# A change to a kernel

A Trainium2 kernel in Tile. Each change is traced through the code before it is run; then its result is given, and at the end why.

## The inputs

From the reference program:

~~~python
D_MODEL = 1024
BATCH = 1
SEQ = 512
DEPTH = 2
GROUP_WIDTH = D_MODEL // 4
D_MIX = 4 * GROUP_WIDTH
EPS = 1e-6
GLA_HEADS = 4
GLA_DK = GROUP_WIDTH // (2 * GLA_HEADS)
GLA_DV = GROUP_WIDTH // GLA_HEADS
GLA_GATE_RANK = 16
GLA_GATE_NORM = 16.0
GLA_CHUNK = 64
DIFF_HEADS = 4
DIFF_DH = GROUP_WIDTH // (2 * DIFF_HEADS)
DIFF_DV = 2 * DIFF_DH
DIFF_BLOCK = 128
ROPE_THETA = 10000.0
S5_CH = 16
S5_GROUPS = GROUP_WIDTH // S5_CH
S5_STATE = 64
LRU_WIDTH = GROUP_WIDTH
LRU_BLOCKS = 4
LRU_BLOCK = LRU_WIDTH // LRU_BLOCKS
LRU_CONV = 4
LRU_C = 8.0
D_FF = 4 * D_MODEL
SPLITS = (GLA_HEADS * GLA_DK, GLA_HEADS * GLA_DK, GLA_HEADS * GLA_DV, GLA_GATE_RANK, GLA_HEADS * GLA_DV,
          DIFF_HEADS * 2 * DIFF_DH, DIFF_HEADS * 2 * DIFF_DH, DIFF_HEADS * DIFF_DV,
          GROUP_WIDTH,
          LRU_WIDTH, LRU_WIDTH)
D_IN = sum(SPLITS)
kernel_name = "hybrid_parallel_gla_diff_s5_rglru"
_first_inputs = setup_inputs
_narrow_inputs = setup_inputs
~~~

The reference program's inputs, by name, type and shape:

~~~text
x: float32 [1, 512, 1024]
ln_mix_pre: float32 [2, 1024]
ln_mix_post: float32 [2, 1024]
ln_ffn_pre: float32 [2, 1024]
ln_ffn_post: float32 [2, 1024]
w_in: float32 [2, 1024, 2320]
w_out: float32 [2, 1024, 1024]
gla_w_gate: float32 [2, 16, 128]
gla_b_gate: float32 [2, 128]
gla_norm: float32 [2, 64]
diff_lq1: float32 [2, 32]
diff_lk1: float32 [2, 32]
diff_lq2: float32 [2, 32]
diff_lk2: float32 [2, 32]
diff_norm: float32 [2, 64]
s5_log_step: float32 [2, 16]
s5_a_re: float32 [2, 16, 64]
s5_a_im: float32 [2, 16, 64]
s5_b_re: float32 [2, 16, 64, 16]
s5_b_im: float32 [2, 16, 64, 16]
s5_c_re: float32 [2, 16, 16, 64]
s5_c_im: float32 [2, 16, 16, 64]
s5_d: float32 [2, 256]
s5_w_glu: float32 [2, 256, 256]
s5_b_glu: float32 [2, 256]
lru_conv_w: float32 [2, 4, 256]
lru_conv_b: float32 [2, 256]
lru_w_a: float32 [2, 4, 64, 64]
lru_b_a: float32 [2, 256]
lru_w_x: float32 [2, 4, 64, 64]
lru_b_x: float32 [2, 256]
lru_lambda: float32 [2, 256]
ffn_w1: float32 [2, 1024, 4096]
ffn_w2: float32 [2, 4096, 1024]
~~~

## The kernel

This version passes the check below. Parts that the changes do not touch are left out, as marked.

~~~python
import math
from contextlib import ExitStack
import numpy as np
import concourse.bass as bass
import concourse.tile as tile
from concourse import mybir
from concourse._compat import with_exitstack
F32 = mybir.dt.float32
F32R = mybir.dt.float32r
BF16 = mybir.dt.bfloat16
I32 = mybir.dt.int32
AF = mybir.ActivationFunctionType
# ... lines 13 to 15 left out
P = 128
T = 512
# ... lines 18 to 22 left out
        return E.tiny.tile([P, n], F32, tag=f"{tag}{s}", name=f"{tag}{s}")
# ... lines 24 to 45 left out
        return E.tiny.tile([P, n], F32, tag=f"{tag}{s}", name=f"{tag}{s}")
# ... lines 47 to 80 left out
C_ID, C_COS, C_SIN, C_CM, C_GM, C_GI, C_BO, C_N = 0, 128, 640, 1152, 1280, 1408, 1536, 1544
def host_consts():
# ... lines 83 to 85 left out
    ang = (np.arange(T, dtype=np.float32)[:, None] * inv[None, :]).astype(np.float32)
    p = np.arange(P)
    sgn = np.where((p % 32) < 16, -1.0, 1.0)
    c[:, C_COS:C_COS + T] = np.cos(ang.astype(np.float64)).astype(np.float32).T[p % 16]
    c[:, C_SIN:C_SIN + T] = np.sin(ang.astype(np.float64)).astype(np.float32).T[p % 16] * sgn[:, None]
# ... lines 91 to 101 left out
def hybrid_trunk(ctx, tc, I, out, consts):
    nc = tc.nc
    E = Env()
    E.nc, E.tc = nc, tc
    v, act, pool, pe, sync = nc.vector, nc.scalar, nc.gpsimd, nc.tensor, nc.sync
    cp = ctx.enter_context(tc.tile_pool(name="cp", bufs=1))
    wp = ctx.enter_context(tc.tile_pool(name="wp", bufs=1))
    sp = ctx.enter_context(tc.tile_pool(name="sp", bufs=1))
    E.tiny = ctx.enter_context(tc.tile_pool(name="tiny", bufs=1))
    psg = ctx.enter_context(tc.tile_pool(name="psg", bufs=1, space=PSUM))
    E.psm = ctx.enter_context(tc.tile_pool(name="psm", bufs=4, space=PSUM))
    uid = [0]
# ... lines 114 to 134 stand in the diff
        pool.memset(t[:, 0:P], 0.0)
    def add_rows(key, ap, rows, width, col=0, st=0):
        sync.dma_start(stage[st][fill[st]:fill[st] + rows, col:col + width], ap)
        PVI[key] = st * P + fill[st]
        fill[st] += rows
    for k in ("ln_mix_pre", "ln_mix_post", "ln_ffn_pre", "ln_ffn_post"):
# ... lines 141 to 145 left out
    for k in ("gla_norm", "diff_norm"):
        sync.dma_start(stage[0][fill[0]:fill[0] + 2, 0:64], I[k])
        add_rows(k, I[k], 2, 64, col=64)
    for k in ("s5_a_re", "s5_a_im"):
        add_rows(k, I[k].rearrange("l (j g) s -> (l j) (g s)", g=2), 16, P, st=1)
    for k in ("diff_lq1", "diff_lk1", "diff_lq2", "diff_lk2"):
        add_rows(k, I[k], 2, 32, st=1)
    lsx = cp.tile([P, 16], F32, name="lsx")
    pool.memset(lsx, 0.0)
    sync.dma_start(lsx[0:2, :], I["s5_log_step"].rearrange("l (j g) -> g (l j)", g=2))
    sync.dma_start(C[:, P:], consts[:, P:])
    ident = C[:, C_ID:C_ID + P]
    E.ident = ident
    specs = []
    def add_w(ap, kc, c0):
        specs.append(ap[kc * P:(kc + 4) * P, c0:c0 + 256].rearrange("(k p) c -> p k c", p=P))
# ... lines 162 to 164 left out
    def w_load(upto):
        while pos[0] <= min(upto, len(specs) - 1):
            i = pos[0]
            raws[i] = wp.tile([P, 4, 256], F32, tag="raw", name=f"raw{i}", bufs=NRAW)
            sync.dma_start(raws[i], specs[i])
            pos[0] += 1
    def w_split(upto):
        while pos[1] <= min(upto, len(specs) - 1):
            i = pos[1]
            w_load(i)
            h = wp.tile([P, 4, 256], F32R, tag="wh", name=f"wh{i}", bufs=NSPL)
            lo = wp.tile([P, 4, 256], F32R, tag="wl", name=f"wl{i}", bufs=NSPL)
            act.copy(h, raws[i])
            v.tensor_tensor(lo, raws[i], h.bitcast(F32), ALU.subtract)
            splits[i] = (h, lo)
            del raws[i]
            pos[1] += 1
    def w_get(i):
        w_split(i + 1)
        w_load(i + NRAW)
        return splits[i]
    def mm3(ps, wh, wl, xh, xl, first, last):
        pe.matmul(ps, wh, xh, start=first, stop=False)
        pe.matmul(ps, wh, xl, start=False, stop=False)
        pe.matmul(ps, wl, xh, start=False, stop=last)
    def gemm_T(wids, xs, consume, korder=False, m0=0):
        ps = {}
# ... lines 192 to 194 left out
        for kh in range(2):
            if korder and kh == 0:
                W = [w_get(w[kh]) for w in wids]
                for k in range(4):
                    for ct in range(len(wids)):
                        for mm in range(2):
                            cs = slice(mm * P, mm * P + P)
# ... lines 202 to 204 left out
            else:
                for ct in range(len(wids)):
                    W = w_get(wids[ct][kh])
                    for mm in range(2):
                        for k in range(4):
                            cs = slice(mm * P, mm * P + P)
# ... lines 211 to 216 left out
    def gemm_tok(wids, xs, consume):
        W = [w_get(wids[0]), w_get(wids[1])]
        for b2 in range(2):
            ps = pg()
            for bb in range(2):
                b = 2 * b2 + bb
                o = ps[:, bb * 256:bb * 256 + 256]
                ts_ = slice(b * P, b * P + P)
                for kk in range(8):
                    h, lo = W[kk // 4]
                    k = kk % 4
                    pe.matmul(o, xs[kk][0][:, ts_], h[:, k, :], start=kk == 0, stop=False)
                    pe.matmul(o, xs[kk][1][:, ts_], h[:, k, :], start=False, stop=False)
# ... lines 230 to 237 stand in the diff
        else:
            act.activation(h, src, AF.Copy, scale=scale)
            v.scalar_tensor_tensor(lo, src, scale, h.bitcast(F32), ALU.mult, ALU.subtract)
        return h, lo
# ... lines 242 to 254 left out
    class SumSq:
        def __init__(self):
            self.acc = None
        def add(self, src):
            sq = w2("sq")
            act.activation(sq, src, AF.Square)
            if self.acc is None:
                self.acc = sq
            else:
                v.tensor_tensor(self.acc, self.acc, sq, ALU.add)
        def tok(self):
            ps = psm()
            for b in range(4):
                pe.matmul(ps[:, b:b + 1], self.acc[:, b * P:b * P + P], C[:, C_BO + 6:C_BO + 7],
                          start=True, stop=True)
            return ps[:, 0:4]
    def bcast_tok(col4):
        ps = psm()
        for b in range(4):
            pe.matmul(ps[:, b * P:b * P + P], col4[:, b:b + 1].to_broadcast([P, P]), ident,
                      start=True, stop=True)
        return ps
    PV = cp.tile([P, 2 * P], F32, name="PV")
    for s in range(2):
        ps = psm()
        pe.transpose(ps[:, 0:P], stage[s][:, 0:P], ident)
        act.copy(PV[:, s * P:s * P + P], ps[:, 0:P])
    def pv(key, l, n, c=0, w=1):
        i = PVI[key] + l * n + c
        return PV[:, i:i + w]
    ps_ls = psm()
    pe.matmul(ps_ls[:, 0:16], C[:, C_GI:C_GI + P], lsx, start=True, stop=True)
    ls_sb = cp.tile([P, 16], F32, name="ls_sb")
    v.tensor_copy(ls_sb, ps_ls[:, 0:16])
    cmask = cp.tile([P, P], BF16, name="cmask")
    identb = cp.tile([P, P], BF16, name="identb")
    gmask = cp.tile([P, P], mybir.dt.uint8, name="gmask")
    rst = cp.tile([P, 512], F32, name="rst")
    def setup_small():
        pool.tensor_copy(cmask, C[:, C_CM:C_CM + P])
        pool.tensor_copy(identb, ident)
        pool.tensor_copy(gmask, C[:, C_GM:C_GM + P])
        pool.memset(rst, 1.0)
        pool.memset(rst.rearrange("p (c t) -> p c t", t=64)[:, :, 0:1], 0.0)
        lam = pv("lru_lambda", 0, 2, 0, 4)
        na, t, s, s2, p = (small(4, f"sf{i}", 1) for i in range(5))
        v.scalar_tensor_tensor(na, lam, -1.0, lam, ALU.mult, ALU.min)
        _, ex = tiny_exp(E, v, na, "el", 4)
# ... lines 303 to 311 left out
        spos = cp.tile([P, 4], F32, name="spos")
        sneg = cp.tile([P, 4], F32, name="sneg")
# ... lines 314 to 316 left out
        E.spos, E.sneg = spos, sneg
        pr = cp.tile([P, 4], F32, name="lampr")
        v.tensor_tensor(pr[:, 0:2], pv("diff_lq1", 0, 1, 0, 2), pv("diff_lk1", 0, 1, 0, 2), ALU.mult)
        v.tensor_tensor(pr[:, 2:4], pv("diff_lq2", 0, 1, 0, 2), pv("diff_lk2", 0, 1, 0, 2), ALU.mult)
        ps = psm()
        pe.matmul(ps[:, 0:4], C[:, C_BO + 6:C_BO + 7].to_broadcast([P, P]), pr, start=True, stop=True)
        sm = small(4, "lams", 1)
        v.tensor_copy(sm, ps[:, 0:4])
        _, ex = tiny_exp(E, v, sm, "el", 4)
        E.lamv = []
        E.dn = []
        for l in range(NL):
            lv = cp.tile([P, 2], F32, name=f"lamv{l}")
            v.memset(lv[:, 0:1], 1.0)
            v.scalar_tensor_tensor(lv[:, 1:2], ex[:, 2 + l:3 + l], LAM_INIT[l], ex[:, l:l + 1],
                                   ALU.subtract, ALU.subtract)
            E.lamv.append(lv)
            dn = cp.tile([P, 1], F32, name=f"dn{l}")
# ... lines 335 to 348 stand in the diff
        for t, k in zip(cn, ("s5_c_re", "s5_c_im")):
            tv = t[:, 0:256].rearrange("p (a d s) -> p a d s", a=2, d=2)
            for dd in range(2):
                sync.dma_start(tv[:, :, dd], I[k][l].rearrange("(a g) q s -> (g q) a s", a=2))
        yield
        are, aim, ls = pv("s5_a_re", l, 8, 0, 8), pv("s5_a_im", l, 8, 0, 8), ls_sb[:, 8 * l:8 * l + 8]
        tt = v.tensor_tensor
        n = 8
        def t8(s, w=1):
            return E.tiny.tile([P, w * n], F32, tag=f"sp_{s}", name=nm(s))
        _, step = tiny_exp(E, v, ls, "ea", n)
# ... lines 360 to 363 left out
        em, mag = tiny_exp(E, v, z, "eb", 2 * n)
# ... lines 365 to 371 left out
        cmw, snw = tiny_cis(E, v, phi, "ci", 8 * n)
        csw = t8("cs", 8)
        v.tensor_scalar(csw, cmw, 1.0, None, ALU.add)
        cm, sn = cmw[:, 0:8], snw[:, 0:8]
        yield
        nr, ni, ar = t8("nr"), t8("ni"), t8("ar")
        v.scalar_tensor_tensor(nr, em, 1.0, cm, ALU.add, ALU.mult)
        tt(nr, nr, em, ALU.add)
        tt(ni, mag, sn, ALU.mult)
        v.tensor_scalar(ar, nr, 1.0, None, ALU.add)
        den, t1, cr, ci = t8("den"), t8("t1"), t8("cr"), t8("ci")
# ... lines 383 to 386 left out
        tt(cr, nr, are, ALU.mult)
        tt(t1, ni, aim, ALU.mult)
        tt(cr, cr, t1, ALU.add)
        tt(cr, cr, den, ALU.mult)
        tt(ci, ni, are, ALU.mult)
        tt(t1, nr, aim, ALU.mult)
        tt(ci, ci, t1, ALU.subtract)
        tt(ci, ci, den, ALU.mult)
        yield
        g = E.prep_eng
        def bc(x, m, j=slice(0, 8)):
# ... lines 398 to 413 stand in the diff
        cmul(bd[0][:, 3], bd[1][:, 3], br, bi, bc(cr, 16), bc(ci, 16), 8, 16)
        for i in (2, 1, 0):
            cmul(bd[0][:, i], bd[1][:, i], bd[0][:, i + 1], bd[1][:, i + 1], bc(ar, 16), bc(ni, 16), 8, 16)
            yield
        for c in range(2):
            for h in range(2):
                for gi in range(2):
                    ps_ = slice(64 * gi, 64 * gi + 64)
# ... lines 422 to 430 stand in the diff
                pool.memset(S["CA"][c][h], 0.0)
        for c in range(2):
            ps = psm()
            for a in range(2):
                pe.transpose(ps[:, a * 128:a * 128 + 128], cn[c][:, a * 128:a * 128 + 128], ident)
            for gi in range(2):
                ps_ = slice(64 * gi, 64 * gi + 64)
                sv = ps[ps_, 0:256].rearrange("p (j g q) -> p j g q", g=2, q=16)[:, :, gi, :]
                act.activation(cd0[c][ps_], sv, AF.Copy, scale=1.0 if c == 0 else -1.0)
            yield
        nai = t8("nai")
        v.tensor_scalar(nai, ni, -1.0, None, ALU.mult)
        for i in range(4):
            s0, s1 = (cd0[0], cd0[1]) if i == 0 else (cd[0][:, i - 1], cd[1][:, i - 1])
            cmul(cd[0][:, i], cd[1][:, i], s0, s1, bc(ar, 16), bc(nai, 16), 8, 16)
            yield
        for c in range(2):
            for gi in range(2):
                ps_ = slice(64 * gi, 64 * gi + 64)
                o = ca0[c][ps_, 0:256].rearrange("p (j q) -> p j q", q=32)[:, :, 16 * gi:16 * gi + 16]
                pool.tensor_copy(o, cd0[c][ps_])
                for h in range(2):
                    o = S["CA"][c][h][ps_].rearrange("p (j i q) -> p i j q", j=4, i=4)[:, :, :, 16 * gi:16 * gi + 16]
                    pool.tensor_copy(o, cd[c][ps_, :, 4 * h:4 * h + 4])
        yield
        for c in range(2):
            for h in range(2):
                ps = psm()
                for j in range(4):
                    pe.transpose(ps[:, j * 128:j * 128 + 128], bx[c][h][:, j * 128:j * 128 + 128], ident)
                act.copy(S["G"][c][h], ps)
                yield
        for h in range(2):
            pool.memset(S["M"][h], 0.0)
            ps = psm()
            for jj in range(4):
                j = 4 * h + jj
                for s in range(4):
                    q0 = jj * 128 + 32 * s
                    for c in range(2):
                        for sp_ in range(4 - s, 4) if False else [s]:
                            pe.matmul(ps[32 * sp_:32 * sp_ + 32, q0:q0 + 32],
                                      bx[c][h][:, jj * 128 + 96:jj * 128 + 128],
                                      ca0[c][:, 32 * j:32 * j + 32],
                                      start=c == 0, stop=c == 1, tile_position=(0, 32 * sp_))
                    if s < 3:
                        m = 32 * (3 - s)
                        for c in range(2):
                            pe.matmul(ps[32 * s:32 * s + 32, q0 + 32:q0 + 32 + m],
                                      bx[c][h][:, jj * 128 + 96:jj * 128 + 128],
                                      S["CA"][c][h][:, jj * 128:jj * 128 + m],
                                      start=c == 0, stop=c == 1, tile_position=(0, 32 * s))
            for s in range(4):
                ps_ = slice(32 * s, 32 * s + 32)
                act.copy(S["M"][h][ps_].rearrange("p (j c) -> p j c", j=4)[:, :, 32 * s:128],
                         ps[ps_].rearrange("p (j c) -> p j c", j=4)[:, :, 32 * s:128])
            yield
        for h in range(2):
            js = slice(4 * h, 4 * h + 4)
            ct, st, rc = (S[k][h].rearrange("p (j c) -> p j c", j=4) for k in ("COS", "SIN", "RC"))
            pool.memset(ct[:, :, 0:1], 1.0)
            pool.memset(st[:, :, 0:1], 0.0)
            for e in range(7):
                m = 1 << e
                wr, wi = (w[:, 8 * e + 8:8 * e + 16] for w in (csw, snw))
                cmul(ct[:, :, m:2 * m], st[:, :, m:2 * m], ct[:, :, 0:m], st[:, :, 0:m],
                     bc(wr, m, js), bc(wi, m, js), 4, m)
                yield
            pool.tensor_copy(rc, bc(m4, 128, js))
            pool.memset(rc[:, :, 0:1], 0.0)
            yield
    def s5_gen(l, u):
        S = E.S[l]
        dcol = pv("s5_d", l, 2, 0, 2)
        wgt = w2("wglu")
        wg = [wgt[:, 256 * k:256 * k + 256] for k in range(2)]
        for k in range(2):
            sync.dma_start(wg[k], I["s5_w_glu"][l, k * P:k * P + P, :])
        u4 = []
        for a in range(2):
            ps = psm()
            for jj in range(4):
                for s in range(4):
                    pe.matmul(ps[32 * s:32 * s + 32, jj * 128:jj * 128 + 128],
                              ident[:, 32 * jj:32 * jj + 32], u[a][:, s::4],
                              start=True, stop=True, tile_position=(0, 32 * s))
            t = w2("u4")
            act.copy(t, ps)
            u4.append(t)
        yield
        X = [[None, None], [None, None]]
        for a in range(2):
            pvv = [psm(), psm()]
            for c in range(2):
                for jj in range(4):
                    cs = slice(jj * 128, jj * 128 + 128)
                    pe.matmul(pvv[c][:, cs], S["G"][c][a][:, cs], u4[a][:, cs], start=True, stop=True)
            yield
            ct, st, rc = S["COS"][a], S["SIN"][a], S["RC"][a]
            t1, t2, t3, t4 = (w2("st") for _ in range(4))
            v.tensor_tensor(t1, pvv[0], ct, ALU.mult)
            v.tensor_tensor(t4, pvv[0], st, ALU.mult)
            v.tensor_tensor(t2, pvv[1], st, ALU.mult)
# ... lines 534 to 541 left out
            for c in range(2):
                q1, q2, xo = w2("q"), w2("q"), w2("X")
                xv = xo.rearrange("p (j c) -> p j c", j=4)
                pool.memset(xv[:, :, 0:1], 0.0)
                v.tensor_tensor(q1, zr, ct if c == 0 else st, ALU.mult)
                v.tensor_tensor(q2, zi, st if c == 0 else ct, ALU.mult)
                a1, a2 = (x.rearrange("p (j c) -> p j c", j=4)[:, :, 0:127] for x in (q1, q2))
                v.tensor_tensor(xv[:, :, 1:128], a1, a2, ALU.subtract if c == 0 else ALU.add)
                X[a][c] = xo
                yield
        yg = []
        for a in range(2):
            ps = psm()
            for s in range(4):
                for mm in range(3):
                    for jj in range(4):
                        if mm == 0:
                            lhs = S["M"][a][:, jj * 128 + 32 * s:jj * 128 + 32 * s + 32]
                            rhs = u4[a][:, jj * 128:jj * 128 + 128]
                        else:
                            lhs = S["CA"][mm - 1][a][:, jj * 128 + 32 * s:jj * 128 + 32 * s + 32]
                            rhs = X[a][mm - 1][:, jj * 128:jj * 128 + 128]
                        pe.matmul(ps[32 * jj:32 * jj + 32, s::4], lhs, rhs,
                                  start=mm == 0, stop=mm == 2, tile_position=(0, 32 * jj))
# ... lines 566 to 570 left out
            yg.append(t)
            yield
        for m in range(2):
            ps = psm()
            for k in range(2):
                pe.matmul(ps, wg[k][:, m * P:m * P + P], yg[k], start=k == 0, stop=k == 1)
            sg = w2("sg")
            act.activation(sg, ps, AF.Sigmoid, bias=pv("s5_b_glu", l, 2, m))
            o = w2("o")
            v.tensor_tensor(o, yg[m], sg, ALU.mult)
            E.mix[4 + m] = hl(o)
            yield
    def lru_gen(l, xr, gt):
# ... lines 584 to 592 left out
        for a in range(2):
            xc = w2("xc")
            cw = [pv("lru_conv_w", l, 8, 2 * t + a) for t in range(4)]
            v.tensor_scalar(xc, xr[a], cw[3], pv("lru_conv_b", l, 2, a), ALU.mult, ALU.add)
            for t in (2, 1, 0):
                s = 3 - t
                v.scalar_tensor_tensor(xc[:, s:512], xr[a][:, 0:512 - s], cw[t], xc[:, s:512], ALU.mult, ALU.add)
# ... lines 600 to 604 left out
            act.activation(r, pr, AF.Sigmoid, bias=pv("lru_b_a", l, 2, a))
            act.activation(i, pi, AF.Sigmoid, bias=pv("lru_b_x", l, 2, a))
            th = w2("th")
            act.activation(th, r, AF.Tanh, scale=E.spos[:, 2 * l + a:2 * l + a + 1])
            v.tensor_tensor(i, i, xc, ALU.mult)
            sets.append((r, i, th))
            yield
        As = []
        for a in range(2):
            r, i, th = sets[a]
            at = w2("a")
            act.activation(at, r, AF.Exp, scale=E.sneg[:, 2 * l + a:2 * l + a + 1])
            As.append(at)
# ... lines 618 to 625 left out
        for a in range(2):
# ... lines 627 to 629 left out
            h = w2("hh")
# ... lines 631 to 633 left out
        for a in range(2):
            gg = w2("gg")
            act.activation(gg, gt[a], AF.Gelu_apprx_tanh)
            o = w2("o")
# ... lines 638 to 648 stand in the diff
                pe.matmul(pst[:, 4 * b + 2 * a:4 * b + 2 * a + 2], sq[:, b * P:b * P + P],
                          C[:, C_BO:C_BO + 2], start=True, stop=True)
            og.append(t)
        yield
        ms = small(16, "ms")
        v.tensor_scalar(ms, pst[:, 0:16], 1.0 / 64, EPS, ALU.mult, ALU.add)
        rs = rsqrt(ms, 16)
        yield
        for a in range(2):
            ps = psm()
            for b in range(4):
                for hh in range(2):
                    c = 4 * b + 2 * a + hh
# ... lines 662 to 668 stand in the diff
            else:
                src = og[a]
            v.tensor_tensor(o, src, ps, ALU.mult)
# ... lines 672 to 698 stand in the diff
        v.tensor_tensor(kst.rearrange("p (c t) -> p c t", t=64), kd.rearrange("p (c t) -> p c t", t=64),
                        dec.to_broadcast([P, 8, 64]), ALU.mult)
# ... lines 701 to 707 stand in the diff
        for b in range(4):
# ... lines 709 to 715 stand in the diff
            kt.append(t)
        yield
        pkv = psm()
        for c in range(7):
            b, e = c // 2, c % 2
            for h in range(4):
# ... lines 722 to 728 stand in the diff
                                   eb[:, c * 64 + 63:c * 64 + 64], pkv[:, c * 64:c * 64 + 64],
                                   ALU.mult, ALU.add)
        yield
        ams = []
        for b in range(4):
            ps = psm()
# ... lines 735 to 741 stand in the diff
                              ps.rearrange("p (h i) -> p h i", h=4))
            ams.append(am)
            yield
        po = [psm(), psm()]
        for b in range(4):
            bs = slice(b * P, b * P + P)
            for hh in range(2):
                for a in range(2):
                    h = 2 * a + hh
                    pe.matmul(po[a][64 * hh:64 * hh + 64, bs], vt[b][:, 64 * h:64 * h + 64],
                              ams[b][:, h * P:h * P + P], start=True, stop=False, tile_position=(0, 64 * hh),
                              skip_group_check=True)
            for e in range(2):
# ... lines 755 to 757 left out
                cs = slice(c * 64, c * 64 + 64)
                for hh in range(2):
                    for a in range(2):
                        pe.matmul(po[a][64 * hh:64 * hh + 64, cs], St[:, c * 64 - 64:c * 64],
# ... lines 762 to 768 stand in the diff
        v.tensor_tensor(t, x, cosr, ALU.mult)
        v.tensor_tensor(sh, sh, sinr, ALU.mult)
# ... lines 771 to 795 stand in the diff
                    pp, mx = [], small(2, "mx")
                    sm = small(2, "sum")
                    nb = small(2, "nb")
                    for c in range(2):
                        ps = psm()
                        pe.matmul(ps[:, 0:n], qz[2 * hh + c][:, i * P:i * P + P], kr[:, 0:n],
                                  start=True, stop=False, skip_group_check=True)
                        pe.matmul(ps[:, i * P:n], identb, cmask, start=False, stop=True, skip_group_check=True)
                        v.reduce_max(mx[:, c:c + 1], ps[:, 0:n], axis=AX.X)
                        pp.append(ps)
                    v.tensor_scalar(nb, mx, -sc, None, ALU.mult)
                    pr = []
                    for c in range(2):
                        p = w2("p")
                        act.activation(p[:, 0:n], pp[c][:, 0:n], AF.Exp, bias=nb[:, c:c + 1], scale=sc,
                                       accum_out=sm[:, c:c + 1])
                        pr.append(p)
# ... lines 813 to 818 left out
                    v.scalar_tensor_tensor(w[:, 0:n], pr[0][:, 0:n], rr[:, 0:1], pr[1][:, 0:n], ALU.mult, ALU.add)
                    pt = psm()
                    for kb in range(i + 1):
# ... lines 822 to 843 stand in the diff
    def advance(n):
        for _ in range(n):
            if not bgs:
                return
            g = bgs.pop(0)
            try:
                next(g)
                bgs.append(g)
            except StopIteration:
                pass
    def run(gen, rate):
        acc = 0.0
        for _ in gen:
# ... lines 857 to 860 left out
    def drain():
        while bgs:
            advance(1)
    COL = dict(gqk=0, gv=256, gog=528, dq=784, dk=1040, dv=1296, u=1552, rx=1808, rg=2064)
    order_in = [ORDER0, ORDER1]
    WID = {}
    for l in range(NL):
        for name in order_in[l]:
            if name == "glr":
# ... lines 870 to 877 left out
        for qd in range(4):
            if qd == 0:
                for g2 in range(2):
# ... lines 881 to 884 left out
                    WID[l, "f1", qd, g2] = [(ids[ct, 0], ids[ct, 1]) for ct in range(2)]
            else:
                for ct in range(4):
                    WID[l, "f1", qd, ct] = [tuple(add_w(I["ffn_w1"][l], 4 * kh, 1024 * qd + 256 * ct)
                                                  for kh in range(2))]
            for ct in range(4):
                WID[l, "f2", qd, ct] = [tuple(add_w(I["ffn_w2"][l], 8 * qd + 4 * kh, 256 * ct)
                                              for kh in range(2))]
# ... lines 893 to 898 stand in the diff
            act.activation(junk, xin[b][h], AF.Square, accum_out=ssq8[:, 2 * b + h:2 * b + h + 1])
    for c in range(8):
# ... lines 901 to 909 stand in the diff
    v.tensor_scalar(ms, ms, 1.0 / D, EPS, ALU.mult, ALU.add)
    rtok = rsqrt(ms, 4)
    rtok_keep = cp.tile([P, 4], F32, name="rtok0")
# ... lines 913 to 915 left out
    def post_norm(l, gkey, fscale, chunks, ssq, g2key, l2, last):
# ... lines 917 to 930 left out
            sc = s2
        bcp = bcast_tok(sc)
        nss = SumSq()
# ... lines 934 to 945 stand in the diff
        ms = small(4, "ms4")
        v.tensor_scalar(ms, pst, 1.0 / D, EPS, ALU.mult, ALU.add)
        y = rsqrt(ms, 4)
        keep = small(4, "rkeep")
        v.tensor_copy(keep, y)
        return keep
    for l in range(NL):
# ... lines 953 to 984 stand in the diff
            return f
        def glr_gen():
# ... lines 987 to 993 stand in the diff
                act.copy(w[:, :, 0:16], rv[:, 4 * kh:4 * kh + 4])
                v.tensor_tensor(w[:, :, 16:32], rv[:, 4 * kh:4 * kh + 4], w[:, :, 0:16].bitcast(F32), ALU.subtract)
            ps = pg()
            for kk in range(8):
# ... lines 998 to 1004 stand in the diff
        started = set()
        def maybe_start():
            def have(*ks):
                return all(k in done for k in ks)
            if "s5" not in started and have("u"):
                started.add("s5")
                bgs.append(s5_gen(l, st["u"]))
            if "lru" not in started and have("rx", "rg"):
                started.add("lru")
# ... lines 1014 to 1020 stand in the diff
        if l == 0:
            for _ in s5_prep_gen(0):
                pass
        done = set()
        for i, name in enumerate(order_in[l]):
            if name == "glr":
                g = glr_gen()
# ... lines 1028 to 1034 stand in the diff
            maybe_start()
        drain()
        assert len(E.mix) == 8, E.mix.keys()
        ssq = SumSq()
        M = [None] * 8
        def ev_out(m, ps):
            t = w2("m")
            act.copy(t, ps)
            M[m] = t
            ssq.add(ps)
        mx = [E.mix[k] for k in range(8)]
# ... lines 1046 to 1051 stand in the diff
        if l + 1 < NL:
            bgs.append(s5_prep_gen(l + 1))
        for qd in range(4):
            SQ = [None] * 8
            def ev_relu(m, ps):
# ... lines 1057 to 1063 stand in the diff
            else:
                for ct in range(4):
# ... lines 1066 to 1075 stand in the diff
                        ssq.add(o)
# ... lines 1077 to 1082 stand in the diff
    for c in range(8):
        ps = psm()
        for b in range(4):
            pe.transpose(ps[:, b * P:b * P + P], X[c][:, b * P:b * P + P], ident)
        o = w2("out")
# ... lines 1088 to 1094 stand in the diff
_INS = ["x", "ln_mix_pre", "ln_mix_post", "ln_ffn_pre", "ln_ffn_post", "w_in", "w_out",
        "gla_w_gate", "gla_b_gate", "gla_norm", "diff_lq1", "diff_lk1", "diff_lq2", "diff_lk2", "diff_norm",
        "s5_log_step", "s5_a_re", "s5_a_im", "s5_b_re", "s5_b_im", "s5_c_re", "s5_c_im",
# ... lines 1098 to 1100 left out
def kernel(**inputs):
    import concourse.bacc as bacc
    from concourse.bass_utils import run_bass_kernel_spmd
# ... lines 1104 to 1111 left out
    out = nc.dram_tensor("out_x", (1, T, D), F32, kind="ExternalOutput").ap()
# ... lines 1113 to 1116 left out
~~~

## The check

Each version is built for the chip and then run in the instruction-level simulator with its race detector on. The run must end, and the outputs must be finite and agree with the reference within bounds. A version can fail by a data race, a semaphore race, a deadlock, NaN or inf, wrong values, a read of memory that it has not written, or a refusal by the build. The simulator fills memory that was never written with NaN and refuses most reads of bytes that still belong to an earlier tile. Tile gives a tile its slot at its first write; tiles of one tag take their slots in the order in which the code first writes them, while other ready work may be reordered; a deadlock over slots is found when the kernel is built.

## Change 1, to the kernel above

~~~diff
--- before.py
+++ after.py
@@ -114,21 +114,24 @@
     def nm(s):
         uid[0] += 1
         return f"{s}_{uid[0]}"
-    def w2(s="w", dt=F32):
-        return sp.tile([P, 512], dt, tag="w2", name=nm(s), bufs=NW2)
+    def alloc(tag):
+        return lambda s="w", dt=F32: sp.tile([P, 512], dt, tag=tag, name=nm(s), bufs=SLOTS[tag])
+    wx, wb, wa, wq = alloc("x"), alloc("b"), alloc("a"), alloc("p")
+    w2 = wb
     def psm():
         return E.psm.tile([P, 512], F32, tag="m", name=nm("pm"))
     def pg():
         return psg.tile([P, 512], F32, tag="g", name=nm("pg"), bufs=4)
     def small(n, s="sm", bufs=2, dt=F32):
         return E.tiny.tile([P, n], dt, tag=f"{s}{n}", name=nm(s), bufs=bufs)
+    dp = ctx.enter_context(tc.tile_pool(name="dp", bufs=1, space=bass.MemoryType.DRAM))
     xin = [[w2("xin") for _ in range(2)] for _ in range(4)]
     C = cp.tile([P, C_N], F32, name="C")
     sync.dma_start(C[:, 0:P], consts[:, 0:P])
     for b in range(4):
         for h in range(2):
             sync.dma_start(xin[b][h], I["x"][0, b * P:b * P + P, h * 512:h * 512 + 512])
-    stage = [w2("stg") for _ in range(2)]
+    stage = [wq("stg") for _ in range(2)]
     PVI = {}
     fill = [0, 0]
     for t in stage:
@@ -230,8 +233,8 @@
                     pe.matmul(o, xs[kk][0][:, ts_], lo[:, k, :], start=False, stop=kk == 7)
                 consume(b, o)
                 yield
-    def hl(src, scale=None):
-        h, lo = w2("h", F32R), w2("l", F32R)
+    def hl(src, scale=None, w=wx):
+        h, lo = w("h", F32R), w("l", F32R)
         if scale is None:
             act.copy(h, src)
             v.tensor_tensor(lo, src, h.bitcast(F32), ALU.subtract)
@@ -335,14 +338,14 @@
             v.tensor_scalar(dn, pv("diff_norm", l, 1), 1.0 - LAM_INIT[l], None, ALU.mult)
             E.dn.append(dn)
     def s5_prep_gen(l):
-        S = dict(G=[[w2("G") for _ in range(2)] for _ in range(2)], M=[w2("M") for _ in range(2)],
-                 CA=[[w2("CA") for _ in range(2)] for _ in range(2)],
-                 COS=[w2("COS") for _ in range(2)], SIN=[w2("SIN") for _ in range(2)],
-                 RC=[w2("RC") for _ in range(2)])
+        S = dict(G=[[wa("G") for _ in range(2)] for _ in range(2)], M=[wa("M") for _ in range(2)],
+                 CA=[[wa("CA") for _ in range(2)] for _ in range(2)],
+                 COS=[wa("COS") for _ in range(2)], SIN=[wa("SIN") for _ in range(2)],
+                 RC=[wa("RC") for _ in range(2)])
         E.S[l] = S
-        brt, bit = w2("br"), w2("bi")
+        brt, bit = wq("br"), wq("bi")
         br, bi = (t[:, 0:128].rearrange("p (j h) -> p j h", h=16) for t in (brt, bit))
-        cn = [w2("cn") for _ in range(2)]
+        cn = [wq("cn") for _ in range(2)]
         for t, k in ((br, "s5_b_re"), (bi, "s5_b_im")):
             for g in range(2):
                 sync.dma_start(t[64 * g:64 * g + 64], I[k][l].rearrange("(j g) p h -> g p j h", g=2)[g])
@@ -398,16 +401,16 @@
             y = x[:, j]
             return y.unsqueeze(2).to_broadcast([P, y.shape[1], m])
         def cmul(o_r, o_i, a_r, a_i, w_r, w_i, j, m):
-            xa, xb = (w2("cm")[:, 0:j * m].rearrange("p (j m) -> p j m", m=m) for _ in range(2))
+            xa, xb = (wq("cm")[:, 0:j * m].rearrange("p (j m) -> p j m", m=m) for _ in range(2))
             g.tensor_tensor(xa, a_r, w_r, ALU.mult)
             g.tensor_tensor(xb, a_i, w_i, ALU.mult)
             g.tensor_tensor(o_r, xa, xb, ALU.subtract)
-            ya, yb = (w2("cm")[:, 0:j * m].rearrange("p (j m) -> p j m", m=m) for _ in range(2))
+            ya, yb = (wq("cm")[:, 0:j * m].rearrange("p (j m) -> p j m", m=m) for _ in range(2))
             g.tensor_tensor(ya, a_r, w_i, ALU.mult)
             g.tensor_tensor(yb, a_i, w_r, ALU.mult)
             g.tensor_tensor(o_i, ya, yb, ALU.add)
-        bx = [[w2("bx") for _ in range(2)] for _ in range(2)]
-        bd = [w2("bd").rearrange("p (i j h) -> p i j h", i=4, h=16) for _ in range(2)]
+        bx = [[wq("bx") for _ in range(2)] for _ in range(2)]
+        bd = [wq("bd").rearrange("p (i j h) -> p i j h", i=4, h=16) for _ in range(2)]
         for c in range(2):
             for h in range(2):
                 pool.memset(bx[c][h], 0.0)
@@ -422,9 +425,9 @@
                     o = bx[c][h][ps_].rearrange("p (j i r) -> p i j r", j=4, i=4)[:, :, :, 16 * gi:16 * gi + 16]
                     pool.tensor_copy(o, bd[c][ps_, :, 4 * h:4 * h + 4])
         yield
-        cd0 = [w2("cd0")[:, 0:128].rearrange("p (j q) -> p j q", q=16) for _ in range(2)]
-        cd = [w2("cd").rearrange("p (i j q) -> p i j q", i=4, q=16) for _ in range(2)]
-        ca0 = [w2("ca0") for _ in range(2)]
+        cd0 = [wq("cd0")[:, 0:128].rearrange("p (j q) -> p j q", q=16) for _ in range(2)]
+        cd = [wq("cd").rearrange("p (i j q) -> p i j q", i=4, q=16) for _ in range(2)]
+        ca0 = [wq("ca0") for _ in range(2)]
         for c in range(2):
             pool.memset(ca0[c][:, 0:256], 0.0)
             for h in range(2):
@@ -638,11 +641,11 @@
             v.tensor_tensor(o, sets[a], gg, ALU.mult)
             E.mix[6 + a] = hl(o)
             yield
-    def head_norm(l, po, g, extra, mixbase):
+    def head_norm(l, po, g, extra, mixbase, w):
         pst = psm()
         og = []
         for a in range(2):
-            t, sq = w2("og"), w2("sq")
+            t, sq = w("og"), w("sq")
             act.activation(t, po[a], AF.Copy, scale=g)
             act.activation(sq, po[a], AF.Square)
             for b in range(4):
@@ -662,7 +665,7 @@
                     pe.matmul(ps[64 * hh:64 * hh + 64, b * P:b * P + P],
                               rs[:, c:c + 1].to_broadcast([P, 64]), ident,
                               start=True, stop=True, tile_position=(0, 64 * hh))
-            o = w2("o")
+            o = w("o")
             if extra is not None:
                 v.tensor_tensor(extra[a], extra[a], og[a], ALU.mult)
                 src = extra[a]
@@ -672,27 +675,27 @@
             E.mix[mixbase + a] = hl(o)
             yield
     def gla_gen(l, q, k, glr, og, vt):
-        wg = w2("wgate")[:, 0:P]
+        wg = wa("wgate")[:, 0:P]
         pool.memset(wg, 0.0)
         for r in range(2):
             sync.dma_start(wg[16 * r:16 * r + 16, :], I["gla_w_gate"][l])
         bg_ = pv("gla_b_gate", l, 1)
         ps = psm()
         pe.matmul(ps, wg, glr, start=True, stop=True)
-        ab, mn = w2("ab"), w2("mn")
+        ab, mn = wa("ab"), wa("mn")
         act.activation(ab, ps, AF.Abs, bias=bg_)
         v.tensor_scalar(mn, ps, bg_, 0.0, ALU.add, ALU.min)
         act.activation(ab, ab, AF.Exp, scale=-1.0)
         act.activation(ab, ab, AF.Ln, bias=1.0)
         yield
         v.tensor_tensor(mn, mn, ab, ALU.subtract)
-        bcum = w2("bcum")
+        bcum = wa("bcum")
         v.tensor_tensor_scan(bcum, rst, mn, 0.0, ALU.mult, ALU.add)
-        eb, enb = w2("eb"), w2("enb")
+        eb, enb = wa("eb"), wa("enb")
         act.activation(eb, bcum, AF.Exp, scale=1.0 / 16)
         act.activation(enb, bcum, AF.Exp, scale=-1.0 / 16)
         yield
-        qd, kd, kst = w2("qd"), w2("kd"), w2("kst")
+        qd, kd, kst = wa("qd"), wa("kd"), wa("kst")
         v.scalar_tensor_tensor(qd, q, 32 ** -0.5, eb, ALU.mult, ALU.mult)
         v.tensor_tensor(kd, k, enb, ALU.mult)
         dec = eb.rearrange("p (c t) -> p c t", t=64)[:, :, 63:64]
@@ -701,7 +704,7 @@
         yield
         qz = []
         for h in range(4):
-            t = w2("qz")
+            t = wa("qz")
             v.tensor_scalar(t, qd, C[:, C_BO + 2 + h:C_BO + 3 + h], None, ALU.mult)
             qz.append(t)
         pt = psm()
@@ -709,7 +712,7 @@
             pe.transpose(pt[:, b * P:b * P + P], kst[:, b * P:b * P + P], ident)
         kt = []
         for e in range(2):
-            t = w2("kt")
+            t = wa("kt")
             o = 1 - e
             pool.memset(t[64 * o:64 * o + 64], 0.0)
             act.copy(t[64 * e:64 * e + 64], pt[64 * e:64 * e + 64])
@@ -722,7 +725,7 @@
                 pe.matmul(pkv[32 * h:32 * h + 32, c * 64:c * 64 + 64],
                           kt[e][:, b * P + 32 * h:b * P + 32 * h + 32], vt[b][:, 64 * h:64 * h + 64],
                           start=True, stop=True, tile_position=(0, 32 * h))
-        St = w2("S")
+        St = wa("S")
         v.tensor_copy(St[:, 0:64], pkv[:, 0:64])
         for c in range(1, 7):
             v.scalar_tensor_tensor(St[:, c * 64:c * 64 + 64], St[:, c * 64 - 64:c * 64],
@@ -735,7 +738,7 @@
             bs = slice(b * P, b * P + P)
             for h in range(4):
                 pe.matmul(ps[:, h * P:h * P + P], kd[:, bs], qz[h][:, bs], start=True, stop=True)
-            am = w2("am")
+            am = wa("am")
             pool.memset(am, 0.0)
             v.copy_predicated(am.rearrange("p (h i) -> p h i", h=4),
                               gmask.unsqueeze(1).to_broadcast([P, 4, P]),
@@ -762,7 +765,7 @@
                                   qz[2 * a + hh][:, cs], start=False, stop=e == 1,
                                   tile_position=(0, 64 * hh), skip_group_check=True)
             yield
-        yield from head_norm(l, po, pv("gla_norm", l, 1), og, 0)
+        yield from head_norm(l, po, pv("gla_norm", l, 1), og, 0, wa)
     def rope(x, cosr, sinr):
         sh, t = w2("sh"), w2("t")
         v.stream_shuffle(sh, x, [(i + 16) % 32 for i in range(32)])
@@ -771,25 +774,20 @@
         o = w2("ro")
         v.tensor_tensor(o, t, sh, ALU.add)
         return o
-    def diff_gen(l, qraw, kraw, vt, rbc):
-        cosr, sinr = w2("cosr"), w2("sinr")
-        v.tensor_tensor(cosr, C[:, C_COS:C_COS + T], rbc, ALU.mult)
-        v.tensor_tensor(sinr, C[:, C_SIN:C_SIN + T], rbc, ALU.mult)
-        yield
+    def diff_gen(l, qs, ks, vt):
         sc = 32 ** -0.5
         po = []
         for a in range(2):
-            qr = rope(qraw[a], cosr, sinr)
-            yield
-            kr = rope(kraw[a], cosr, sinr)
-            yield
+            qr, kr = qs[a], ks[a]
             qz = []
             for m in range(4):
                 t = w2("qz")
                 v.tensor_scalar(t, qr, C[:, C_BO + 2 + m:C_BO + 3 + m], None, ALU.mult)
                 qz.append(t)
             yield
-            wT = [[w2("wT") for _ in range(4)] for _ in range(2)]
+            tA, tB, tC = [w2("wT"), w2("wT")], [w2("wT"), w2("wT")], w2("wT")
+            wT = [[tA[hh], tB[hh][:, 0:384], tC[:, 256 * hh:256 * hh + 256], tB[hh][:, 384:512]]
+                  for hh in range(2)]
             for i in range(4):
                 n = (i + 1) * P
                 for hh in range(2):
@@ -822,22 +820,22 @@
                         pe.transpose(pt[:, kb * P:kb * P + P], w[:, kb * P:kb * P + P], ident)
                     for kb in range(i + 1):
                         if kb % 2 == 0:
-                            act.copy(wT[hh][kb][:, i * P:i * P + P], pt[:, kb * P:kb * P + P])
+                            act.copy(wT[hh][kb][:, (i - kb) * P:(i - kb) * P + P], pt[:, kb * P:kb * P + P])
                         else:
-                            v.tensor_copy(wT[hh][kb][:, i * P:i * P + P], pt[:, kb * P:kb * P + P])
+                            v.tensor_copy(wT[hh][kb][:, (i - kb) * P:(i - kb) * P + P], pt[:, kb * P:kb * P + P])
                     yield
             ps = psm()
             for kb in range(4):
                 for hh in range(2):
                     h = 2 * a + hh
                     pe.matmul(ps[64 * hh:64 * hh + 64, kb * P:512], vt[kb][:, 64 * h:64 * h + 64],
-                              wT[hh][kb][:, kb * P:512], start=kb == 0, stop=kb == 3,
+                              wT[hh][kb], start=kb == 0, stop=kb == 3,
                               tile_position=(0, 64 * hh), skip_group_check=True)
             t = w2("po")
             act.copy(t, ps)
             po.append(t)
             yield
-        yield from head_norm(l, po, E.dn[l], None, 2)
+        yield from head_norm(l, po, E.dn[l], None, 2, w2)
     E.S, E.mix = {}, {}
     E.prep_eng = v
     bgs = []
@@ -893,6 +891,14 @@
     w_load(NRAW - 1)
     ssq8 = small(8, "ssq8", 1)
     X, XG = [None] * 8, [None] * 8
+    XD = [None] * 8
+    def spill(c, xn):
+        XD[c] = dp.tile([P, T], F32, tag=f"xd{c}", name=nm("xd"), bufs=2)
+        sync.dma_start(XD[c], xn)
+    def reload():
+        for c in range(8):
+            X[c] = w2("xr")
+            sync.dma_start(X[c], XD[c])
     for b in range(4):
         for h in range(2):
             junk = w2("junk")
@@ -901,9 +907,10 @@
         ps = psm()
         for b in range(4):
             pe.transpose(ps[:, b * P:b * P + P], xin[b][c // 4][:, (c % 4) * P:(c % 4) * P + P], ident)
-        X[c] = w2("x")
-        v.tensor_copy(X[c], ps)
-        XG[c] = hl(X[c], pv("ln_mix_pre", 0, 8, c))
+        xn = w2("x")
+        v.tensor_copy(xn, ps)
+        XG[c] = hl(xn, pv("ln_mix_pre", 0, 8, c))
+        spill(c, xn)
     ms = small(4, "ms4")
     s8 = ssq8.rearrange("p (b h) -> p b h", h=2)
     v.tensor_tensor(ms, s8[:, :, 0], s8[:, :, 1], ALU.add)
@@ -934,12 +941,11 @@
         for c in range(8):
             t = w2("t")
             v.scalar_tensor_tensor(t, chunks[c], pv(gkey, l, 8, c), bcp, ALU.mult, ALU.mult)
-            xn = w2("x")
-            v.tensor_tensor(xn, X[c], t, ALU.add)
-            X[c] = xn
+            v.tensor_tensor(X[c], X[c], t, ALU.add)
             if not last:
-                XG[c] = hl(xn, pv(g2key, l2, 8, c))
-                nss.add(xn)
+                XG[c] = hl(X[c], pv(g2key, l2, 8, c))
+                nss.add(X[c])
+                spill(c, X[c])
         if last:
             return None
         pst = nss.tok()
@@ -953,32 +959,35 @@
         E.mix = {}
         st = {}
         rb = bcast_tok(rtok)
-        rbc = w2("rbc")
+        rbc = cp.tile([P, T], F32, tag="rbc", name=nm("rbc"))
         act.copy(rbc, rb)
+        st["cosr"], st["sinr"] = wb("cosr"), wb("sinr")
+        v.tensor_tensor(st["cosr"], C[:, C_COS:C_COS + T], rbc, ALU.mult)
+        v.tensor_tensor(st["sinr"], C[:, C_SIN:C_SIN + T], rbc, ALU.mult)
         def ev_mul(key):
             st[key] = [None, None]
+            w = wa if key == "gqk" else wb
             def f(m, ps):
-                t = w2(key)
+                t = w(key)
                 v.tensor_tensor(t, ps, rbc, ALU.mult)
                 st[key][m] = t
             return f
-        def ev_raw(key):
+        def ev_rope(key):
             st[key] = [None, None]
             def f(m, ps):
-                t = w2(key)
-                act.copy(t, ps)
-                st[key][m] = t
+                st[key][m] = rope(ps, st["cosr"], st["sinr"])
             return f
         def ev_silu(key):
             st[key] = [None, None]
             def f(m, ps):
-                t = w2(key)
+                t = wa(key)
                 v.tensor_tensor(t, ps, rbc, ALU.mult)
                 act.activation(t, t, AF.Silu)
                 st[key][m] = t
             return f
         def ev_tok(key):
-            tl = [w2(key), w2(key)]
+            w = wa if key == "gv" else wb
+            tl = [w(key), w(key)]
             st[key] = [tl[b // 2][:, (b % 2) * 256:(b % 2) * 256 + 256] for b in range(4)]
             def f(b, o):
                 act.activation(st[key][b], o, AF.Copy, scale=rtok[:, b:b + 1])
@@ -987,7 +996,7 @@
             raw = small(128, "glrw", 1)
             rv = raw.rearrange("p (k c) -> p k c", k=8)
             sync.dma_start(rv, I["w_in"][l, :, 512:528].rearrange("(k p) c -> p k c", p=P))
-            wz = [w2("wz", F32R) for _ in range(2)]
+            wz = [wa("wz", F32R) for _ in range(2)]
             for kh in range(2):
                 w = wz[kh].rearrange("p (k c) -> p k c", k=4)
                 act.activation(wz[kh], C[:, C_COS:C_COS + T], AF.Copy, scale=0.0)
@@ -998,7 +1007,7 @@
                 for e in range(2):
                     pe.matmul(ps, wz[kk // 4][:, (kk % 4) * P:(kk % 4) * P + P], XG[kk][e],
                               start=kk == 0 and e == 0, stop=kk == 7 and e == 1)
-            t = w2("glr")
+            t = wa("glr")
             v.tensor_tensor(t, ps, rbc, ALU.mult)
             st["glr"] = t
             yield
@@ -1014,7 +1023,7 @@
                 bgs.append(lru_gen(l, st["rx"], st["rg"]))
             if "diff" not in started and have("dq", "dk", "dv"):
                 started.add("diff")
-                bgs.append(diff_gen(l, st["dq"], st["dk"], st["dv"], rbc))
+                bgs.append(diff_gen(l, st["dq"], st["dk"], st["dv"]))
             if "gla" not in started and have("gqk", "gv", "glr", "gog"):
                 started.add("gla")
                 bgs.append(gla_gen(l, st["gqk"][0], st["gqk"][1], st["glr"], st["gog"], st["gv"]))
@@ -1028,7 +1037,7 @@
             elif name in ("gv", "dv"):
                 g = gemm_tok(WID[l, name], XG, ev_tok(name))
             else:
-                ev = ev_raw if name in ("dq", "dk") else ev_silu if name == "gog" else ev_mul
+                ev = ev_rope if name in ("dq", "dk") else ev_silu if name == "gog" else ev_mul
                 g = gemm_T([tuple(WID[l, name])], XG, ev(name), korder=(i == 0))
             run(g, RATE_IN)
             done.add(name)
@@ -1046,6 +1055,7 @@
         for g2 in range(2):
             for _ in gemm_T(WID[l, "out", g2], mx, ev_out, korder=(g2 == 0), m0=4 * g2):
                 pass
+        reload()
         rtok = post_norm(l, "ln_mix_post", None, M, ssq, "ln_ffn_pre", l, False)
         F = [None] * 8
         ssq = SumSq()
@@ -1057,7 +1067,7 @@
                 r, s = w2("r"), w2("s")
                 act.activation(r, ps, AF.Relu)
                 v.tensor_tensor(s, r, r, ALU.mult)
-                SQ[m] = hl(s)
+                SQ[m] = hl(s, w=wb)
             if qd == 0:
                 for g2 in range(2):
                     run(gemm_T(WID[l, "f1", qd, g2], XG, ev_relu, korder=(g2 == 0), m0=4 * g2), 0.5)
@@ -1066,10 +1076,10 @@
                     run(gemm_T(WID[l, "f1", qd, ct], XG, ev_relu, m0=2 * ct), 0.5)
             def ev_f2(m, ps):
                 if qd == 0:
-                    F[m] = w2("f")
+                    F[m] = wx("f")
                     act.copy(F[m], ps)
                 else:
-                    o = F[m] if qd < 3 else w2("f")
+                    o = F[m] if qd < 3 else wx("f")
                     v.tensor_tensor(o, F[m], ps, ALU.add)
                     F[m] = o
                     if qd == 3:
@@ -1077,6 +1087,7 @@
             for ct in range(4):
                 run(gemm_T(WID[l, "f2", qd, ct], SQ, ev_f2, korder=(ct == 0), m0=2 * ct), 0.5)
         drain()
+        reload()
         last = l + 1 == NL
         rtok = post_norm(l, "ln_ffn_post", rtok, F, ssq, None if last else "ln_mix_pre",
                          None if last else l + 1, last)
@@ -1088,7 +1099,8 @@
         (act.copy if c % 2 else v.tensor_copy)(o, ps)
         sync.dma_start(out[0, :, c * P:c * P + P].rearrange("(b p) f -> p b f", p=P),
                        o.rearrange("p (b f) -> p b f", b=4))
-NW2, NRAW, NSPL = 70, 4, 3
+SLOTS = dict(x=24, b=27, a=16, p=8)
+NRAW, NSPL = 3, 3
 RATE_IN = 6.0
 ORDER0 = ["dq", "dk", "dv", "rx", "rg", "u", "gqk", "glr", "gog", "gv"]
 ORDER1 = ["u", "rx", "rg", "dq", "dk", "dv", "gqk", "glr", "gog", "gv"]
~~~

### Trace

1. Diff, in order.
   - One tag `w` of 70 slots becomes x, b, a and p, with `SLOTS = dict(x=24, b=27, a=16, p=8)`; `w2 = wb`. A DRAM pool `dp` appears, and `stage` moves to p.
   - `hl` takes `w`, default x.
   - `s5_prep_gen`: the S tiles go to a; br, bi, cn, cm, bx, bd, cd0, cd and ca0 go to p.
   - `head_norm` takes `w`; the gla tiles go to a.
   - `diff_gen` gets already roped q and k; wT is packed into five tiles instead of eight.
   - `spill` and `reload` move X through DRAM; `post_norm` updates X in place.
   - `rbc` moves to `cp`; cosr and sinr are built per layer; `ev_raw` becomes `ev_rope`, which reads PSUM.
   - SQ goes to b, F to x. `NRAW` goes from 4 to 3.

2. Space. sp grows by (75 − 70) × 2048 = 10240 bytes per partition, `raw` shrinks by 4096, and `rbc` adds 2048, so the growth is 8192 bytes. The tiny pool stands partly in lines left out, so the total cannot be formed. The visible large parts are 153600 for sp, 12288 for raw, 24576 for wh and wl, and about 12 KiB for cp, some 202600 bytes. The Trainium skill's SBUF page gives about 208 KiB usable, so nothing printed shows an overflow.

3. wT packing. For kb=0 the tile is 512 wide, for kb=1 it is `tB[hh][:, 0:384]`, for kb=2 it is 256 columns of `tC`, and for kb=3 it is `tB[hh][:, 384:512]`. The writes go to `(i - kb) * P`. For kb=1, i=1 to 3 fill 0, 128 and 256, ending at 384. For kb=3, i=3 fills 0 to 128. The matmul output `kb * P:512` has width 512, 384, 256 and 128. Every byte read has a writer, and the widths match.

4. `ev_rope` reads PSUM. `stream_shuffle(sh, x, ...)` and the multiply by cosr both run on VectorE, which can read PSUM, and each has one PSUM input. cosr holds the table times rbc, so the token scale is kept because the partition shuffle leaves the column alone. This closes.

5. Spill and reload. `XD[c]` is written by `sync.dma_start(XD[c], xn)` before `reload` reads it. The Trainium skill's DMA page says that two DMAs on one queue are not ordered, and that the completion semaphore is what orders them. `XD[c]` is a pool tile, so Tile tracks the write and the read and emits that wait. This closes.

6. Tag x. XG holds 16 of 24. Mix pairs take 16 more, of which 8 fit while XG lives. Question: can pair five block the gemms that would free XG? The late gemms evacuate to a. S fills all 16 slots of a (4+2+4+2+2+2) until `s5_gen` reads it, and its last read of S comes before `hl(o)`. So a can free without the blocked pair, and the gemms can go on. No cycle is evident. F (8) plus XG (16) is 24, which fits; the second F set comes after the last f1 read of XG.

7. Tag b in the FFN. SQ takes 16, with r, s, sq and an accumulator besides; 27 covers one quarter, and the f2 gemms need nothing from the next quarter. In post_norm, M (8), X (8), t, sq and accumulators also stay under 27.

8. Tag p, eight slots. `stage` takes two and frees them after the transposes into PV. Then `s5_prep_gen(0)` runs whole before the layer 0 gemms. First writes in code order:
   - br, bi by DMA: 2 slots.
   - cn[0], cn[1] by DMA: 4.
   - `pool.memset(bx[c][h], 0.0)` four times: 8, full.
   - the first `cmul`: xa, xb, then `o_r` = `bd[0][:, 3]`, then ya, yb, then `bd[1][:, 3]`.

9. Question: who can free a slot for xa? br and bi are inputs of this very `cmul(bd[0][:, 3], bd[1][:, 3], br, bi, ...)`, so they stay. bx is written by `pool.tensor_copy(o, bd[c][ps_, ...])` and read by later transposes, all behind bd, so its four stay. cn is read only by `pe.transpose(ps[...], cn[c][...], ident)`, which needs the DMA, ident and a PSUM slot, not bd. Those transposes may run ahead; the copies out of PSUM wait for cd0, but two of four `m` slots cover both. So cn can release two slots.

10. With that most favourable reordering, p holds br, bi, bx ×4 and two free slots. xa and xb take them: 8 of 8. Next comes `g.tensor_tensor(o_r, xa, xb, ALU.subtract)`, the first write of bd[0]. It needs a ninth slot. xa and xb are released only after this subtract. br is still read by `g.tensor_tensor(ya, a_r, w_i, ...)` and bi by `yb`; ya and yb come after bd[0] in tag order. bx waits for bd.

11. Could the order of first writes spare it? If bd[0] came before bx, slots would remain. But the memsets stand before the `cmul`, and tiles of a tag are first written in code order. Nor could a stage slot help, because the eight are already counted without stage. The printed lines from the `cmul` definition to its call are continuous, so no left-out line frees anything there.

12. Size of the need: br, bi, four bx, xa, xb and bd[0] are nine simultaneous tiles. The old single tag of 70 held them. No schedule meets nine with eight.

13. Weighing. The wT, rope, DRAM and x/b/a checks close. The space sum stays open but nothing printed points to an overflow. The p tag demand is certain on every schedule and falls in the first preparation pass, before any values form. The forecast is that bd[0] waits for a slot which only the completion of its own `cmul` could free, so the build should find a deadlock over slots.

Verdict before the run: it deadlocks (chance of passing: 4 in 100).

### Result

The version deadlocked.

~~~text
DeadlockException: Deadlock detected!
Tile glrw_1339_7554 (needed by I-7555, InstDMACopy from kernel.py::998) is waiting for a slot of tag 'glrw128' of pool 'tiny' (bufs=1); all of that tag's slots are held by glrw_530_2397.
Tile bd_113_548 (needed by I-558, InstTensorTensor from kernel.py::407) is waiting for a slot of tag 'p' of pool 'sp' (bufs=8); all of that tag's slots are held by bi_96_414, br_95_413, bx_109_544, bx_110_545, bx_111_546, bx_112_547, cm_115_554, cm_116_555.
Tile ebex_3482 (needed by I-3485, InstTensorTensor from kernel.py::41) is waiting for a slot of tag 'ebex' (without tag= or offset=, a tile's tag is its name) of pool 'tiny' (bufs=1); all of that tag's slots are held by ebex_473.
Tile cies2_3569 (needed by I-3571, InstTensorScalarPtr from kernel.py::73) is waiting for a slot of tag 'cies2' (without tag= or offset=, a tile's tag is its name) of pool 'tiny' (bufs=1); all of that tag's slots are held by cies2_514.
Tile cs_718_3574 (needed by I-3575, InstTensorScalarPtr from kernel.py::377) is waiting for a slot of tag 'sp_cs' of pool 'tiny' (bufs=1); all of that tag's slots are held by cs_101_519.
Tile ar_725_3612 (needed by I-3616, InstTensorScalarPtr from kernel.py::384) is waiting for a slot of tag 'sp_ar' of pool 'tiny' (bufs=1); all of that tag's slots are held by ar_104_523.
Tile cr_728_3619 (needed by I-3625, InstTensorTensor from kernel.py::390) is waiting for a slot of tag 'sp_cr' of pool 'tiny' (bufs=1); all of that tag's slots are held by cr_107_530.
Tile pg_446_1942 (needed by I-1950, InstMatmult from kernel.py::190) is waiting for a slot of tag 'g' of pool 'psg' (bufs=4); all of that tag's slots are held by pg_238_1246, pg_239_1247, pg_369_1639, pg_370_1640.
Tile wh13_2088 (needed by I-2090, InstTensorCopy from kernel.py::180) is waiting for a slot of tag 'wh' of pool 'wp' (bufs=3); all of that tag's slots are held by wh10_1840, wh11_1944, wh12_2052.
[cut]
~~~

## Trying a fix

Steps 9 to 12 found it: `bd_113_548` is the ninth tile there, and the eight holders printed on its line are `br`, `bi`, four `bx` and two `cm`. A repair can fit both `cmul` chains into eight slots; packing half-empty tiles costs no SBUF, unlike raising `p=8`.

~~~diff
--- before.py
+++ after.py
@@ -344,6 +344,6 @@
                  RC=[wa("RC") for _ in range(2)])
         E.S[l] = S
-        brt, bit = wq("br"), wq("bi")
-        br, bi = (t[:, 0:128].rearrange("p (j h) -> p j h", h=16) for t in (brt, bit))
+        bri = wq("br")
+        br, bi = (bri[:, 128 * i:128 * i + 128].rearrange("p (j h) -> p j h", h=16) for i in range(2))
         cn = [wq("cn") for _ in range(2)]
         for t, k in ((br, "s5_b_re"), (bi, "s5_b_im")):
@@ -402,9 +402,11 @@
             return y.unsqueeze(2).to_broadcast([P, y.shape[1], m])
         def cmul(o_r, o_i, a_r, a_i, w_r, w_i, j, m):
-            xa, xb = (wq("cm")[:, 0:j * m].rearrange("p (j m) -> p j m", m=m) for _ in range(2))
+            xt = wq("cm")
+            xa, xb = (xt[:, 256 * i:256 * i + j * m].rearrange("p (j m) -> p j m", m=m) for i in range(2))
             g.tensor_tensor(xa, a_r, w_r, ALU.mult)
             g.tensor_tensor(xb, a_i, w_i, ALU.mult)
             g.tensor_tensor(o_r, xa, xb, ALU.subtract)
-            ya, yb = (wq("cm")[:, 0:j * m].rearrange("p (j m) -> p j m", m=m) for _ in range(2))
+            yt = wq("cm")
+            ya, yb = (yt[:, 256 * i:256 * i + j * m].rearrange("p (j m) -> p j m", m=m) for i in range(2))
             g.tensor_tensor(ya, a_r, w_i, ALU.mult)
             g.tensor_tensor(yb, a_i, w_r, ALU.mult)
@@ -426,9 +428,10 @@
                     pool.tensor_copy(o, bd[c][ps_, :, 4 * h:4 * h + 4])
         yield
-        cd0 = [wq("cd0")[:, 0:128].rearrange("p (j q) -> p j q", q=16) for _ in range(2)]
+        cdt = wq("cd0")
+        cd0 = [cdt[:, 128 * i:128 * i + 128].rearrange("p (j q) -> p j q", q=16) for i in range(2)]
         cd = [wq("cd").rearrange("p (i j q) -> p i j q", i=4, q=16) for _ in range(2)]
-        ca0 = [wq("ca0") for _ in range(2)]
+        cat = wq("ca0")
+        ca0 = [cat[:, 256 * i:256 * i + 256] for i in range(2)]
         for c in range(2):
-            pool.memset(ca0[c][:, 0:256], 0.0)
             for h in range(2):
                 pool.memset(S["CA"][c][h], 0.0)
@@ -449,4 +452,5 @@
             yield
         for c in range(2):
+            v.memset(ca0[c], 0.0)
             for gi in range(2):
                 ps_ = slice(64 * gi, 64 * gi + 64)
~~~

First chain: one `br` tile, four `bx`, two `bd` and one `cm` make eight, once `cn` has gone, as the message shows it does. Second: four `bx`, one `cd0`, two `cd` and one `cm` make eight; `ca0`, now cleared after the `cmul` loop, takes the slot of `cm`. The largest `cm` half is 4 × 64 = 256 columns. No space is added. Exact fits leave no margin, and tag b, the DRAM tiles and the open SBUF total may hide another fault. Chance of passing: 52 in 100.

The patched version passed the check.

The run confirms that both `cmul` chains fit the eight slots and that the check meets no second fault behind it; the patched version was not run on a chip. The patch cures the fault for the check and keeps the four tags at their sizes. It gives up the early clear of `ca0`, now on VectorE after the `cmul` loop, and leaves the first chain dependent on `cn` having gone. No packing was tested alone.

## Why change 1 failed

A tile takes a slot at its first write and keeps it until its last accessor; the check's text gives the first half, and the holders in the message bear out the second, since each still has a reader to come. Under it, a temporary whose release needs the next tile's first write counts together with that tile. Before the change, the one tag of 70 slots held this scratch. The other waits in the message were consequences: they are gone with the same slot counts.

On a chip. The build stops while the instructions are being ordered, so no program exists and nothing reaches a chip.

The trace in hindsight. The forecast was right. Steps 8 to 10 decided it, and step 12's nine recounts to 2 + 4 + 2 + 1. The result settles step 9's question, since `cn` is absent from the holders. Step 1 names the old tag `w`; the code has `tag="w2"`, and nothing in the forecast rests on the name. The closings of the other tags in steps 6 and 7 lean on a broad count, and step 2 leaves its total open because of the left-out tiny tiles. The patched version leaves the x, b and a allocations and all slot counts alone, so its pass speaks for these steps in the simulator's check, though not for each count by itself.

To carry over. When a shared slot tag is split into small ones, list each tag's first writes in code order and count which tiles must be live together, including tiles cleared early by a memset and temporaries whose release needs the next tile's first write.
